# A change to a kernel

A Trainium2 kernel in raw Bass. Each change is traced through the code before it is run; then its result is given, and at the end why.

## The inputs

From the reference program:

~~~python
D_MODEL = 1024
BATCH = 1
SEQ = 256
DEPTH = 1
CHUNK = 64
Q_BLOCK = 128
SB_HEADS = 8
SB_HEAD_DIM = 64
DA_HEADS = 4
DA_HEAD_DIM = 64
SB_WIDTH = SB_HEADS * SB_HEAD_DIM
DA_WIDTH = DA_HEADS * 2 * DA_HEAD_DIM
IN_WIDTH = 3 * SB_WIDTH + 3 * DA_WIDTH
N_BRANCH = 2
ROPE_THETA = 500000.0
ROPE_DIM = DA_HEAD_DIM // 4
D_FF = ((8 * D_MODEL // 3 + 255) // 256) * 256
EPS = 1e-6
NEG_INF = -1e30
DEPTH_2 = 2
N_A = DEPTH_2 // 2
N_B = DEPTH_2 - N_A
RMS_EPS = 1e-6
FOX_HEADS = 16
FOX_HEAD_DIM = D_MODEL // FOX_HEADS
FOX_WIDTH = FOX_HEADS * FOX_HEAD_DIM
MLA_HEADS = 16
MLA_NOPE = 64
MLA_ROPE = 32
MLA_V = 64
KV_RANK = 4 * MLA_V
Q_RANK = 12 * MLA_V
ROPE_THETA_2 = 10000.0
D_FF_2 = ((8 * D_MODEL // 3 + 255) // 256) * 256
_drawn_inputs = setup_inputs
def setup_inputs(seed=0):
    out = dict(first_inputs(seed))
    for name, value in second_inputs(seed + 1).items():
        if name != "x":
            out[name + "_2"] = value
    return out
def setup_inputs(seed=0):
    import zlib
    import numpy as np
    out = dict(_drawn_inputs(seed))
    spreads = {}
    factors = {'g_q': 4.433,
     'g_k': 5.702,
     'lam_q1': 8.0,
     'lam_k2': 2.751,
     'g_sub': 4.644,
     'b_gate': 8.0,
     'g_ffn': 3.568,
     'attn_norm_2': 6.24,
     'ffn_norm_2': 3.477,
     'kv_norm_2': 8.0,
     'ckv_norm_2': 8.0,
     'cq_norm_2': 8.0,
     'final_norm_2': 2.785}
    for name, (base, spread) in spreads.items():
        noise = np.random.default_rng([zlib.crc32(name.encode()), seed]).standard_normal(out[name].shape)
        drawn = base * np.exp(spread * noise) if base else spread * noise
        out[name] = __import__('jax').numpy.asarray(drawn.astype(out[name].dtype))
    for name, factor in factors.items():
        out[name] = (out[name] * factor).astype(out[name].dtype)
    return out
~~~

## The kernel

This version passes the check below. Parts that the changes do not touch are left out, as marked.

~~~python
from contextlib import ExitStack
import numpy as np
import concourse.bass as bass
from concourse import mybir
P = 128
TOK = 256
D = 1024
NC = D // P
DFF = ((8 * D // 3 + 255) // 256) * 256
NG = DFF // 256
# ... lines 11 to 16 stand in the diff
NORMS = 7
LAMBDA_INIT = 0.2
TWO_PI = (6.28125, 0.0019350051879882812, 3.0199157663e-07)
SB, DA, GATE, BRANCH, WOUT, FFN1 = 0, 12, 24, 40, 48, 56
FOX = FFN1 + 6 * NG
FOXO = FOX + 24
FFN2 = FOXO + 8
DQ = FFN2 + 6 * NG
# ... lines 25 to 32 left out
V_BGATE = 64
# ... lines 34 to 37 left out
V_GSUB = 90
V_LAM = 91
V_BF = V_LAM + 256
V_WF = V_BF + 16
V_END = V_WF + 128
# ... lines 43 to 53 left out
C_COLS = 2304
C_END = 2307
# ... lines 56 to 59 left out
def trunk(nc, xT_d, slab_d, vec_d, con_d, pos_d, out_d):
    f32, f32r, i32 = mybir.dt.float32, mybir.dt.float32r, mybir.dt.int32
    ALU, ACT = mybir.AluOpType, mybir.ActivationFunctionType
    with ExitStack() as ctx:
        def sb(name, shape, dt=f32):
            return ctx.enter_context(nc.sbuf_tensor(name, shape, dt))
        def sem(name):
            return ctx.enter_context(nc.semaphore(name))
        stage = sb("stage", [P, SLOTS, SLAB])
        w_hi = sb("w_hi", [P, SLOTS, SLAB], f32r)
        w_lo = sb("w_lo", [P, SLOTS, SLAB], f32r)
        xT = sb("xT", [P, NC, TOK])
        a_pair = sb("a_pair", [P, NC, 2 * TOK], f32r)
        a_hi, a_lo = a_pair[:, :, 0:TOK], a_pair[:, :, TOK:2 * TOK]
        arena = sb("arena", [P, 10240])
        arena_r = sb("arena_r", [P, 8192], f32r)
        vec = sb("vec", [P, V_END])
        con = sb("con", [P, C_END])
# ... lines 78 to 82 left out
        pos = sb("pos", [P, TOK], i32)
        o_raw = sb("o_raw", [P, 2, TOK])
        forget = sb("forget", [P, 96])
# ... lines 86 to 89 left out
        soft_t = sb("soft_t", [P, 2, 384])
        tmp = sb("tmp", [P, 6, TOK])
        small = sb("small", [P, 64])
        bank = [ctx.enter_context(nc.psum_tensor(f"bank{i}", [P, 512], f32)) for i in range(8)]
        def span(t, a, n):
            return t[:, a:a + n]
# ... lines 96 to 98 left out
        sb_v = span(arena, 2048, 1024).rearrange("p (t n) -> p t n", t=2)
        da_q, da_k = chunks(arena, 3072, 4), chunks(arena, 4096, 4)
        da_v = span(arena, 5120, 1024).rearrange("p (t n) -> p t n", t=2)
        gates = chunks(arena, 6144, 16)
        fox_q, fox_k = chunks(arena, 0, 8), chunks(arena, 2048, 8)
        fox_v = span(arena, 4096, 2048).rearrange("p (t n) -> p t n", t=2)
        mla_q, mla_k = chunks(arena, 0, 16), chunks(arena, 4096, 16)
        mla_v = span(arena, 8192, 2048).rearrange("p (t n) -> p t n", t=2)
        eps_v = span(arena, 8192, TOK)
        k_rope = span(arena, 3840, TOK)
# ... lines 109 to 113 left out
        sp_hi, sp_lo = (span(arena_r, at, 1024).rearrange("p (e n) -> p e n", e=2) for at in (4096, 5120))
        tri = span(arena_r, 6144, 2 * P)
        pick = sb("pick", [P, HEADS], f32r)
        decay = span(arena_r, 6144, TOK)
# ... lines 118 to 121 left out
        wf = span(vec, V_WF, 128).rearrange("p (k h) -> p k h", h=HEADS)
        wf_split = sb("wf_split", [P, NC, 32], f32r)
        wf_hi, wf_lo = wf_split[:, :, 0:16], wf_split[:, :, 16:32]
        ident = span(con, C_ID, P)
        ones = span(con, C_ONES, P)
        eps = span(con, C_COLS, 1)
        lam_sum, lam_exp, neg_lam, g_sub, neg_b = (small[:, 0:2], small[:, 2:4], small[:, 4:5], small[:, 5:6],
# ... lines 129 to 135 stand in the diff
        bhi_ready, blo_ready = sem("bhi_ready"), sem("blo_ready")
        sum_done, r_ready, col_done, col_ready = sem("sum_done"), sem("r_ready"), sem("col_done"), sem("col_ready")
        qk_taken, v_taken = sem("qk_taken"), sem("v_taken")
        z_done, z_log, z_masked, incl_done, a_exp, a_masked, sbo_done, sbo_hi, sbo_lo = (
            sem(n) for n in ("z_done", "z_log", "z_masked", "incl_done", "a_exp", "a_masked",
                             "sbo_done", "sbo_hi", "sbo_lo"))
        g_taken, g_scaled, g_ready, branch_taken = (sem(n) for n in ("g_taken", "g_scaled", "g_ready", "branch_taken"))
        pair_sq, pair_sum, pair_r, pair_n, pair_ready = (
            sem(n) for n in ("pair_sq", "pair_sum", "pair_r", "pair_n", "pair_ready"))
        rot_done = [sem(f"rot_done{i}") for i in range(2)]
        lam_ready, lamx_ready, lamc_ready = sem("lam_ready"), sem("lamx_ready"), sem("lamc_ready")
        ds_done, ds_taken, ds_exp, dp_ready, dt_done, dt_taken, do_done, do_taken, dms_done, dr_ready, \
            dn_ready, do_hi, do_lo = (
                sem(n) for n in ("ds_done", "ds_taken", "ds_exp", "dp_ready", "dt_done", "dt_taken", "do_done",
                                 "do_taken", "dms_done", "dr_ready", "dn_ready", "do_hi", "do_lo"))
        mix_ready, mhi_ready, mlo_ready = sem("mix_ready"), sem("mhi_ready"), sem("mlo_ready")
        acc_done = sem("acc_done")
        low_taken, gu_taken, gu_scaled, silu_ready, up_taken, ff_made, ffhi_ready, fflo_ready = (
            sem(n) for n in ("low_taken", "gu_taken", "gu_scaled", "silu_ready", "up_taken", "ff_made", "ffhi_ready",
                             "fflo_ready"))
        wf_ready, wfhi_ready, f_done, f_abs, f_log, f_ready, c_done, pick_ready, chi_ready, decay_ready = (
            sem(n) for n in ("wf_ready", "wfhi_ready", "f_done", "f_abs", "f_log", "f_ready", "c_done", "pick_ready",
                             "chi_ready", "decay_ready"))
        s_done, s_taken, p_exp, p_ready, t_done, t_taken, o_done, o_hi, o_lo = (
            sem(n) for n in ("s_done", "s_taken", "p_exp", "p_ready", "t_done", "t_taken", "o_done", "o_hi", "o_lo"))
        epsv_ready, latms_ready, lathi_ready, latlo_ready, latsum_done, latr_ready, latcol_done, latcol_ready = (
            sem(n) for n in ("epsv_ready", "latms_ready", "lathi_ready", "latlo_ready", "latsum_done", "latr_ready", "latcol_done",
                             "latcol_ready"))
        uq_taken, rq_ready, uk_taken, uv_taken, rope_ready, krope_ready = (
            sem(n) for n in ("uq_taken", "rq_ready", "uk_taken", "uv_taken", "rope_ready", "krope_ready"))
        fin_made = sem("fin_made")
        trig_arg, trig_ready = sem("trig_arg"), sem("trig_ready")
        out_ready, fin_squared, fin_added, fin_gained = (sem(n) for n in ("out_ready", "fin_squared", "fin_added", "fin_gained"))
        sq_made, sq_added, sq_first = sem("sq_made"), sem("sq_added"), sem("sq_first")
        silu_scaled, trig_signed = sem("silu_scaled"), sem("trig_signed")
        pick_clear = sem("pick_clear")
        swap_clear, sine_signed = sem("swap_clear"), sem("sine_signed")
        tri_made, pad_clear, sp_high, sp_low = (sem(n) for n in ("tri_made", "pad_clear", "sp_high", "sp_low"))
        dve_step, act_step = sem("dve_step"), sem("act_step")
        def soft_scale(g):
            return 0.125 if g < HEADS else 96.0 ** -0.5
        def latent(i):
            if i < 6:
                return span(vec, V_CQ + i, 1), cq_hi[:, i, :], cq_lo[:, i, :]
            return span(vec, V_CKV + i - 6, 1), ckv_hi[:, i - 6, :], ckv_lo[:, i - 6, :]
        def lat_bank(i):
            return half((4, 0, 1, 2)[i % 4], 0)
        def gain(m, c):
            return span(vec, V_GAIN + 8 * m + c, 1)
        def half(b, i):
            return bank[b][:, i * TOK:(i + 1) * TOK]
        def acc(n):
            return half(n // 2, n % 2)
        QK_BANK, V_BANK = (4, 0, 1, 2), 3
        def qk_half(J, c):
            if J > 4 and c == 0:
                return half(2, 1)
            return half(QK_BANK[c], 0)
# ... lines 194 to 200 left out
        def da_pair(p):
            return span(arena, (3072, 4096)[p % 2] + 2 * TOK * (p // 2), 2 * TOK)
        def da_swapped(p):
            return tmp[:, 2 * (p % 2):2 * (p % 2) + 2, :]
        def kv_banks(e):
            return ((0, 1), (2, 3), (5, 6), (0, 1))[e]
        def uq_out(h):
            return half((4, 0, 1, 2)[h % 4], 0)
        def add_index(m):
            return 7 * m + (6 if m > 4 else 0)
        outT, gained, squared = chunks(arena, 0, 8), chunks(arena, 2048, 8), chunks(arena, 4096, 8)
        OUT_PARTS = ((0, 1), (1, 2), (3, 2), (5, 2), (7, 1))
# ... lines 213 to 227 stand in the diff
            def ffn_loads(base):
                for n in range(base, base + 5):
                    load(n, n)
                with sp.Fori(0, NG - 1) as i:
                    for c, shift in enumerate((1, 1, -2, 0, 0, 0)):
                        n = base + 5 + c
                        sp.wait_ge(lo_made, i * SLOTS + (n + 1 - SLOTS))
                        sp.dma_start(stage[:, n % SLOTS, :],
                                     slab_d[bass.ds(i * SLOTS + (n + shift), 1)].rearrange("a p n -> p (a n)")
                                     ).then_inc(loaded[n % SLOTS], 16)
                load(base + 6 * NG - 1, base + 6 * NG - 1)
            def swap_halves(p):
                sp.wait_ge(pair_n, p + 1)
                if p == 0:
                    sp.wait_ge(swap_clear, 1)
                if p >= 2:
                    sp.wait_ge(pair_ready, p - 1)
                x = da_pair(p).rearrange("p (c t) -> p c t", t=TOK)
                for head in (0, 64):
                    for to, at in ((head, head + 8), (head + 8, head)):
                        sp.dma_start(da_swapped(p)[to:to + 8, :, :], x[at:at + 8, :, :]).then_inc(rot_done[p % 2], 16)
# ... lines 249 to 261 left out
            for i, (c, count) in enumerate(OUT_PARTS[:-1]):
                sp.wait_ge(out_ready, i + 1)
                sp.dma_start(out_d[:, c:c + count, :], outT[:, c:c + count, :]).then_inc(out_done, 16)
            sp.wait_ge(out_done, 16 * len(OUT_PARTS))
        @block.tensor
        def _(pe):
            def mm(out, lhsT, rhs, start):
                return nc.tensor.matmul(out, lhsT, rhs, start=start, stop=True, skip_group_check=True)
            def by_weights(slot, col, out, x_hi, x_lo, start):
                hi, lo = w_hi[:, slot, col:col + P], w_lo[:, slot, col:col + P]
                mm(out, hi, x_hi, start)
                mm(out, hi, x_lo, False)
                return mm(out, lo, x_hi, False)
            def by_tokens(hi, lo, out, x_hi, x_lo, start):
                mm(out, x_hi, hi, start)
# ... lines 277 to 283 stand in the diff
                        return mm(outs[i], w_hi[:, slot, w], a_lo[:, k, :], False)
                    mm(outs[i], w_hi[:, slot, w], a_hi[:, k, :], k == 0)
# ... lines 286 to 295 stand in the diff
                for ins in last:
                    ins.then_inc(slab_done, 1)
            def column_slab(n, slot, out, hi=a_hi, lo=a_lo, kv=False):
                pe.wait_ge(lo_made, n + 1)
                for k in range(NC):
                    if kv:
                        pe.wait_ge(blo_ready, k + 1)
                    last = by_weights(slot, k * P, out, hi[:, k, :], lo[:, k, :], k == 0)
                last.then_inc(slab_done, 1)
            def row_slab(n, slot, x_hi, x_lo, first, free={}):
                pe.wait_ge(lo_made, n + 1)
                for c in range(NC):
                    if c in free:
                        pe.wait_ge(*free[c])
                    last = by_weights(slot, c * P, acc(c), x_hi, x_lo, first and c % 2 == 0)
                last.then_inc(slab_done, 1)
            def last_rows(n, xs, hi_ready, lo_ready, head=4):
# ... lines 313 to 316 left out
                x_hi, x_lo = xs[1]
                pe.wait_ge(*lo_ready[0])
                pe.wait_ge(lo_made, n + 1)
# ... lines 320 to 322 left out
                pe.wait_ge(lo_made, n + 2)
                for c in range(head):
                    mm(acc(c), w_hi[:, s1, c * P:c * P + P], x_hi, False)
                    mm(acc(c), w_lo[:, s1, c * P:c * P + P], x_hi, False)
                pe.wait_ge(*lo_ready[1])
                for c in range(head):
                    ended(c, mm(acc(c), w_hi[:, s1, c * P:c * P + P], x_lo, False))
                for c in range(head, NC):
                    for j, slot in enumerate((s0, s1)):
                        last = by_weights(slot, c * P, acc(c), *xs[j], False)
                        if c == NC - 1:
                            last.then_inc(slab_done, 1)
                    ended(c, last)
            def norm_sum(m):
                pe.wait_ge(in_con, 16)
                pe.wait_ge(sq_added, add_index(m) + 7)
                mm(half(7, 0), ones, sumsq[:, :], True).then_inc(sum_done, 1)
            def norm_cols(source, ready, count, out, done):
                pe.wait_ge(ready, count)
                for t in range(2):
                    last = mm(out[:, t:t + 1], source[0:1, t * P:(t + 1) * P], con[0:1, C_ONES:C_ONES + 1], True)
                last.then_inc(done, 1)
            def qkv_slab(J, c, n, m):
                slot = n % SLOTS
                if c < 4:
                    if J:
# ... lines 349 to 356 stand in the diff
                if J and c == 4:
                    pe.wait_ge(v_taken, J)
                for k in range(4):
                    w = slice(k * TOK, (k + 1) * TOK)
                    for t in range(2):
                        x = (slice(None), 4 * (c - 4) + k, slice(t * P, t * P + P))
                        last = by_tokens(w_hi[:, slot, w], w_lo[:, slot, w], half(V_BANK, t), a_hi[x], a_lo[x],
                                         c == 4 and k == 0 and t == 0)
                last.then_inc(slab_done, 1)
            def sb_scores(c):
# ... lines 367 to 369 left out
                rows = (slice(0, 64), slice(64, 128))
                for e, r in enumerate(rows):
                    mm(bank[6 + e][:, 0:256], sb_k[r, c, 0:P], sb_q[r, c, :], True)
                for e, r in enumerate(rows):
                    mm(bank[6 + e][:, 256:384], sb_k[r, c, P:TOK], sb_q[r, c, P:TOK], False).then_inc(z_done, 1)
            def sb_between(c):
# ... lines 376 to 378 left out
                for e in range(2):
                    b = bank[6 + e]
                    pe.wait_ge(sp_low, 2 * c + e + 1)
                    for part in (sp_hi, sp_lo):
                        mm(b[:, 0:384], tri[:, 0:P], part[:, e, 0:384], False)
                    for part in (sp_hi, sp_lo):
                        last = mm(b[:, 128:384], tri[:, P:2 * P], part[:, e, 256:512], False)
                    last.then_inc(incl_done, 1)
            def values(v, h, dim, probs, out):
                mm(out[:, 0:TOK], v[:, 0, h * dim:(h + 1) * dim], probs[:, 0:256], True)
                return mm(out[:, P:TOK], v[:, 1, h * dim:(h + 1) * dim], probs[:, 256:384], False)
            def pair_values(v, c, out, done):
                at = [(v[:, :, (2 * c + e) * 64:(2 * c + e + 1) * 64], out[64 * e:64 * e + 64, :]) for e in range(2)]
                for e, (w, o) in enumerate(at):
                    mm(o[:, 0:TOK], w[:, 0, :], soft_t[:, e, 0:256], True)
                for e, (w, o) in enumerate(at):
                    mm(o[:, P:TOK], w[:, 1, :], soft_t[:, e, 256:384], False).then_inc(done, 1)
# ... lines 396 to 401 left out
            def da_norm_sum(p):
# ... lines 403 to 405 left out
                mm(bank[0][:, :], con[:, C_PAIR:C_PAIR + P], sq[:, :], True).then_inc(pair_sum, 1)
# ... lines 407 to 424 left out
            def da_values(h):
# ... lines 426 to 431 left out
                values(da_v, h, 128, soft_t[:, h % 2, :], half(5, 0)).then_inc(do_done, 1)
            def da_out_sum(h):
                pe.wait_ge(do_taken, h + 1)
                mm(half(1, 0), ones, sq[:, 0:TOK], True).then_inc(dms_done, 1)
# ... lines 436 to 493 left out
            def wide_slab(n, slot, out):
                pe.wait_ge(lo_made, n + 1)
# ... lines 496 to 522 left out
            def ffn(f, base):
# ... lines 524 to 526 left out
                first_column_slabs(base, [half(4, 0), half(5, 0)], 2 * f + 1)
# ... lines 528 to 534 left out
                    ffn_round(f, base, i)
                ffn_round(f, base, NG - 1, last=True)
            def rows_out(base, xs, hi_ready, lo_ready, free={}, head=4):
                for c in range(NC - 2):
                    pe.wait_ge(*lo_ready(c))
                    row_slab(base + c, (base + c) % SLOTS, *xs(c), c == 0, {} if c else free)
                    attend(base + c)
# ... lines 542 to 554 stand in the diff
                    n = DA + 6 * (J - 2) + c
                    qkv_slab(J, c, n, 0)
                    attend(n)
            for c in range(16):
                n = GATE + c
                if c >= 2:
                    pe.wait_ge(g_taken, c - 1)
                else:
# ... lines 563 to 567 left out
            for s in range(8):
# ... lines 569 to 578 left out
                pe.wait_ge(lo_made, n + 1)
# ... lines 580 to 588 left out
            for J in range(4, 8):
                for c in range(6):
                    n = FOX + 6 * (J - 4) + c
                    qkv_slab(J, c, n, 2)
# ... lines 593 to 617 left out
            for i in range(9):
# ... lines 619 to 629 left out
                if i == 6:
                    pe.wait_ge(sq_added, add_index(5) - 1)
                    pe.wait_ge(epsv_ready, 1)
                    mm(half(7, 0), ones, sumsq[:, :], True).then_inc(latsum_done, 1)
            pe.wait_ge(latlo_ready, 8)
            for e in range(4):
                m, banks = UK + e, kv_banks(e)
                pe.wait_ge(lo_made, m + 1)
# ... lines 638 to 651 left out
                if e == 0:
                    pe.wait_ge(sq_added, add_index(5))
                    pe.wait_ge(latr_ready, 1)
                    mm(half(7, 0), ones, sumsq[:, :], True).then_inc(latsum_done, 1)
                if e == 1:
                    norm_cols(rKV, latr_ready, 2, bank[7][:, 256:258], latcol_done)
            for s in range(12):
# ... lines 659 to 661 left out
                pe.wait_ge(lo_made, n + 1)
# ... lines 663 to 686 left out
        def _(act):
# ... lines 688 to 692 left out
            def split_hi(n, slot, turn):
                act.wait_ge(loaded[slot], 16 * (turn + 1))
                nc.scalar.activation(w_hi[:, slot, :], stage[:, slot, :], ACT.Copy).then_inc(hi_made, 1)
# ... lines 696 to 713 left out
            def squares(m, chunks_):
                for c in chunks_:
                    if c == 0:
                        nc.scalar.activation(sumsq[:, :], xT[:, c, :], ACT.Square).then_inc(sq_first, 1)
                    else:
                        square(xT[:, c, :], add_index(m) + c - 1)
            def norm_start(m):
                for c in range(NC):
                    act.wait_ge(x_ready, 8 * (m - 1) + c + 1)
                    nc.scalar.activation(a_hi[:, c, :], xT[:, c, :], ACT.Copy, scale=gain(m, c)
                                         ).then_inc(ahi_ready, 1)
                    squares(m, (c,))
# ... lines 726 to 728 left out
            def v_out(J, v, n):
                act.wait_ge(slab_done, n + 1)
                act.wait_ge(col_ready, 1 if J < 4 else 2)
                j = J % 2 if J < 4 else J - 4
                for t in range(2):
                    last = nc.scalar.activation(v[:, t, j * TOK:(j + 1) * TOK], half(V_BANK, t), ACT.Copy,
                                                scale=r_col[:, t:t + 1])
                last.then_inc(v_taken, 1)
            def latent_split(i):
# ... lines 738 to 745 left out
                nc.scalar.activation(hi, raw, ACT.Copy, scale=g).then_inc(lathi_ready, 1)
# ... lines 747 to 752 left out
            def sb_high(c):
                for e in range(2):
# ... lines 755 to 757 left out
                    nc.scalar.activation(sp_hi[:, e, 0:384], soft_p[:, e, :], ACT.Copy).then_inc(sp_high, 1)
            def sb_exp(c):
                for e in range(2):
                    act.wait_ge(incl_done, 2 * c + e + 1)
                    nc.scalar.activation(soft_t[:, e, :], bank[6 + e][:, 0:384], ACT.Exp).then_inc(a_exp, 1)
            def sb_out(c):
                act.wait_ge(sbo_done, 2 * c + 2)
                nc.scalar.activation(oa_hi[:, c, :], half(5, 0), ACT.Copy).then_inc(sbo_hi, 1)
# ... lines 766 to 773 left out
            def da_turned(h):
                act.wait_ge(dt_done, h + 1)
                nc.scalar.activation(soft_t[:, h % 2, :], bank[0][:, 0:384], ACT.Copy).then_inc(dt_taken, 1)
# ... lines 777 to 780 left out
            def da_out_norm(h):
                act.wait_ge(dms_done, h + 1)
                inverse_rms(tmp[:, 4, :], half(1, 0), P).then_inc(dr_ready, 1)
            def da_out(h):
                act.wait_ge(dn_ready, h + 1)
                nc.scalar.activation(ob_hi[:, h, :], tmp[:, 5, :], ACT.Copy).then_inc(do_hi, 1)
            def exps(g):
                act.wait_ge(s_taken, g + 1)
                for t, cols in enumerate((slice(0, 128), slice(128, 384))):
                    i = 2 * (g % 2) + t
                    last = nc.scalar.activation(soft_p[:, g % 2, cols], soft_s[:, g % 2, cols], ACT.Exp,
                                                scale=soft_scale(g), bias=s_neg[:, i:i + 1],
                                                accum_out=s_sum[:, i:i + 1])
                last.then_inc(p_exp, 1)
            def turned(g):
                act.wait_ge(t_done, g + 1)
                nc.scalar.activation(soft_t[:, g % 2, :], bank[7][:, 0:384], ACT.Copy).then_inc(t_taken, 1)
            def out_hi(k):
                act.wait_ge(o_done, 2 * k + 2)
                nc.scalar.activation((fo_hi if k < 8 else mo_hi)[:, k % 8, :], half(5, 0), ACT.Copy).then_inc(o_hi, 1)
# ... lines 801 to 825 left out
            def silu(q, p, scaled, count):
                act.wait_ge(scaled, count)
                nc.scalar.activation(tmp[:, 2 + p, :], tmp[:, p, :], ACT.Silu).then_inc(silu_ready, 1)
            def ff_high(q, p):
                act.wait_ge(ff_made, q + 1)
                nc.scalar.activation(ff_hi[:, p, :], tmp[:, 4 + p, :], ACT.Copy).then_inc(ffhi_ready, 1)
            def low_out(n, i):
                act.wait_ge(slab_done, n + 1)
                nc.scalar.activation(low[:, i, :], half(4 + (0, 2, 1, 3)[i], 1), ACT.Copy).then_inc(low_taken, 1)
            def ffn_first(f, base):
                q = 22 * f
                for c in range(5):
# ... lines 838 to 855 left out
                    split_hi(n + SLOTS, n % SLOTS, n // SLOTS + 1)
            def ffn_round(f, base, i, last=False):
                for c in range(5 if last else 6):
# ... lines 859 to 869 left out
                    if not last or n + SLOTS < NSLAB:
                        act.wait_ge(slab_done, n + 1)
                        split_hi(n + SLOTS, slot, i + (base - 1 + c) // SLOTS + 1)
            def ffn(f, base):
                ffn_first(f, base)
                with act.Fori(1, NG - 1) as i:
                    ffn_round(f, base, i)
                ffn_round(f, base, NG - 1, last=True)
                nc.scalar.preload_act_table_set("natural_log_exp_and_others")
            def after_rows(base, m):
                norm_start(m)
# ... lines 881 to 900 stand in the diff
            for n in range(DA, GATE):
                if n == DA:
                    nc.scalar.activation(tri, con[:, C_TRI:C_TRI + 2 * P], ACT.Copy).then_inc(tri_made, 1)
                    act.wait_ge(lam_ready, 1)
                    nc.scalar.activation(lam_exp, lam_sum, ACT.Exp).then_inc(lamx_ready, 1)
                if n - 1 in SB_AT:
                    sb_high(SB_AT[n - 1])
# ... lines 908 to 911 left out
            def gates_out(c):
# ... lines 913 to 915 left out
                nc.scalar.activation(x, x, ACT.Exp, scale=-1.0).then_inc(g_ready, 2)
            for c in range(16):
                n = GATE + c
                if 1 <= c < 5:
# ... lines 920 to 922 left out
                    inverse_rms(tmp[:, 4:6, :].rearrange("p c t -> p (c t)"), bank[0][:, :], 64
# ... lines 924 to 947 left out
            for n in range(FOX, FOXO):
# ... lines 949 to 953 left out
                if n == FOX + 4:
                    act.wait_ge(f_abs, 1)
                    log1p_exp(forget[:, 32:64]).then_inc(f_log, 1)
# ... lines 957 to 1011 left out
            for c in range(NC):
                act.wait_ge(x_ready, 8 * 5 + c + 1)
                nc.scalar.activation(squared[:, c, :], xT[:, c, :], ACT.Square).then_inc(fin_squared, 1)
                for i in {5: (0,), 7: (6, 7)}.get(c, ()):
                    nc.scalar.activation(gained[:, i, :], xT[:, i, :], ACT.Copy, scale=gain(6, i)).then_inc(fin_made, 1)
# ... lines 1017 to 1019 left out
            nc.scalar.dma_start(out_d[:, c:c + count, :], outT[:, c:c + count, :]).then_inc(out_done, 16)
        @block.vector
        def _(dve):
# ... lines 1023 to 1027 left out
            def times(out, a, b):
                return nc.vector.tensor_tensor(out, a, b, ALU.mult)
            def minus_abs(out, x):
                return nc.vector.scalar_tensor_tensor(out, x, -1.0, x, ALU.mult, ALU.min)
            def minus_hi(out, a, hi):
                return nc.vector.tensor_tensor(out, a, hi.bitcast(f32), ALU.subtract)
            def split_lo(n, slot):
                dve.wait_ge(hi_made, n + 1)
                minus_hi(w_lo[:, slot, :], stage[:, slot, :], w_hi[:, slot, :]).then_inc(lo_made, 1)
            def next_lo(n):
                if n + SLOTS - LAG < NSLAB:
                    split_lo(n + SLOTS - LAG, (n - LAG) % SLOTS)
            def scaled_lo(out, x, g, hi):
                return nc.vector.scalar_tensor_tensor(out, x, g, hi.bitcast(f32), ALU.mult, ALU.subtract)
            def acc_ready(m, c, last_slab):
                if c < NC - 2:
                    dve.wait_ge(acc_done, 3 * (m - 1) + c // 2 + 1)
                else:
                    dve.wait_ge(slab_done, last_slab + 1)
            def residual(m, c, last_slab):
                acc_ready(m, c, last_slab)
                nc.vector.tensor_tensor(xT[:, c, :], xT[:, c, :], acc(c), ALU.add).then_inc(x_ready, 1)
            def norm_start(m, last_slab):
                def low(c):
# ... lines 1052 to 1059 stand in the diff
            def column(m, count):
                dve.wait_ge(col_done, count)
                nc.vector.tensor_copy(r_col[:, :], bank[7][:, 256:258]).then_inc(col_ready, 1)
            def qk_out(J, c, n):
                q, k = ((sb_q, sb_k), (da_q, da_k), (fox_q, fox_k), (fox_q, fox_k))[J // 2]
                of, i = divmod(c, 2) if J < 4 else (c % 2, c // 2)
                chunk = 2 * (J % 2 if J < 4 else J - 4) + i
                src = qk_half(J, c)
                dve.wait_ge(slab_done, n + 1)
                dve.wait_ge(r_ready, 1 if J < 4 else 3)
                if c < 2 and J < 2:
                    nc.vector.scalar_tensor_tensor(q[:, chunk, :], src, 0.125, rB[:, :], ALU.mult, ALU.mult
# ... lines 1072 to 1074 left out
            def sb_softplus(c):
                for e in range(2):
                    dve.wait_ge(z_log, 2 * c + e + 1)
                    chain(nc.vector.scalar_tensor_tensor(soft_p[:, e, :], bank[6 + e][:, 0:384], 0.0,
                                                         soft_s[:, e, :], ALU.max, ALU.add))
                    own = soft_p[:, e, :].rearrange("p (b t) -> p b t", t=P)[:, 0:3:2, :]
                    below = con[:, C_TRI:C_TRI + P].unsqueeze(1).to_broadcast([P, 2, P])
                    nc.vector.scalar_tensor_tensor(own, below, 1.0, own, ALU.add, ALU.mult).then_inc(z_masked, 1)
                for e in range(2):
                    dve.wait_ge(sp_high, 2 * c + e + 1)
                    minus_hi(sp_lo[:, e, 0:384], soft_p[:, e, :], sp_hi[:, e, 0:384]).then_inc(sp_low, 1)
            def sb_out(c):
                dve.wait_ge(sbo_hi, c + 1)
                minus_hi(oa_lo[:, c, :], half(5, 0), oa_hi[:, c, :]).then_inc(sbo_lo, 1)
            def masked_max(i, b, mask, s, cols):
                return nc.vector.tensor_tensor_reduce(
                    out=s[:, cols], in0=b[:, cols], in1=con[:, mask + cols.start:mask + cols.stop], scale=1.0,
                    scalar=-3.0e38, op0=ALU.add, op1=ALU.max, accum_out=s_max[:, i:i + 1])
            TILES = (slice(0, 128), slice(128, 384))
            def da_max(h):
# ... lines 1095 to 1101 left out
                nc.vector.tensor_scalar(s_neg[:, 0:4], s_max[:, 0:4], -0.125, None, ALU.mult).then_inc(ds_taken, 1)
# ... lines 1103 to 1121 left out
            def da_out_low(h):
                dve.wait_ge(do_hi, h + 1)
                minus_hi(ob_lo[:, h, :], tmp[:, 5, :], ob_hi[:, h, :]).then_inc(do_lo, 1)
# ... lines 1125 to 1142 left out
            def out_low(k):
                hi, lo = (fo_hi, fo_lo) if k < 8 else (mo_hi, mo_lo)
                dve.wait_ge(o_hi, k + 1)
                minus_hi(lo[:, k % 8, :], half(5, 0), hi[:, k % 8, :]).then_inc(o_lo, 1)
# ... lines 1147 to 1181 left out
            def gate(q, p, lows):
                both_halves(tmp[:, p, :], 4 + 2 * p, p, lows + 1).then_inc(gu_taken, 1)
                dve.wait_ge(gu_taken, q + 1)
                times(tmp[:, p, :], tmp[:, p, :], rB[:, :]).then_inc(gu_scaled, 1)
            def plain_gate(n, q):
                dve.wait_ge(slab_done, n + 1)
                times(tmp[:, 0, :], half(4, 0), rB[:, :]).then_inc(gu_taken, 1)
            def silu_out(q, p):
                dve.wait_ge(silu_ready, q + 1)
                times(tmp[:, p, :], tmp[:, 2 + p, :], rB[:, :]).then_inc(silu_scaled, 1)
            def up(q, p, lows, ups):
                both_halves(tmp[:, 4 + p, :], 5 + 2 * p, 2 + p, lows + 2).then_inc(up_taken, 1)
                dve.wait_ge(up_taken, ups + 1)
                dve.wait_ge(silu_scaled, q + 1)
                times(tmp[:, 4 + p, :], tmp[:, 4 + p, :], tmp[:, p, :]).then_inc(ff_made, 1)
# ... lines 1197 to 1201 left out
            def ff_low(q, p):
                dve.wait_ge(ffhi_ready, q + 1)
                minus_hi(ff_lo[:, p, :], tmp[:, 4 + p, :], ff_hi[:, p, :]).then_inc(fflo_ready, 1)
# ... lines 1205 to 1220 left out
            def ffn_round(f, base, i, last=False):
                def round_lo(c):
                    n = base - 1 + 6 * i + c
                    if not last or n + SLOTS - LAG < NSLAB:
                        split_lo(n + SLOTS - LAG, (base - 1 + c - LAG) % SLOTS)
# ... lines 1226 to 1238 left out
                    ff_low(q, p)
            def ffn(f, base):
                ffn_first(f, base)
                with dve.Fori(1, NG - 1) as i:
                    ffn_round(f, base, i)
                ffn_round(f, base, NG - 1, last=True)
                if f < 2:
# ... lines 1246 to 1270 stand in the diff
            minus_hi(wf_lo, wf, wf_hi).then_inc(wf_ready, 1)
            sign, sine = small[:, 6:7], con[:, C_SIN:C_SIN + TOK]
            nc.vector.tensor_tensor_reduce(out=tmp[:, 4, 0:P], in0=con[:, C_ROT:C_ROT + P], in1=con[:, C_NEG:C_NEG + P],
                                           scale=1.0, scalar=0.0, op0=ALU.mult, op1=ALU.add, accum_out=sign
                                           ).then_inc(sine_signed, 1)
            dve.wait_ge(sine_signed, 1)
            nc.vector.tensor_scalar(sine, sine, sign, None, ALU.mult).then_inc(sine_signed, 1)
            for n in range(DA, GATE):
                attend_first(n)
                if n == DA:
                    dve.wait_ge(lamx_ready, 1)
                    chain(nc.vector.tensor_tensor(neg_lam, lam_exp[:, 1:2], lam_exp[:, 0:1], ALU.subtract))
                    chain(nc.vector.tensor_scalar(neg_lam, neg_lam, -LAMBDA_INIT, None, ALU.add))
# ... lines 1284 to 1287 left out
            def normed_pair(p):
                x = da_pair(p)
                dve.wait_ge(pair_r, p + 1)
                nc.vector.scalar_tensor_tensor(x, x, span(vec, V_GQ + p % 2, 1),
                                               tmp[:, 4:6, :].rearrange("p c t -> p (c t)"), ALU.mult, ALU.mult
                                               ).then_inc(pair_n, 1)
            def rotated_pair(p):
                x, r = da_pair(p).rearrange("p (c t) -> p c t", t=TOK), da_swapped(p)
                sin, cos = (con[:, at:at + TOK].unsqueeze(1).to_broadcast([P, 2, TOK]) for at in (C_SIN, C_COS))
# ... lines 1297 to 1300 left out
                nc.vector.tensor_tensor(x, x, r, ALU.add).then_inc(pair_ready, 1)
# ... lines 1302 to 1336 left out
            dve.wait_ge(in_pos, 16)
# ... lines 1338 to 1347 left out
            nc.vector.tensor_scalar(arg[0:32, :], arg[0:32, :], 1.5707964, None, ALU.add).then_inc(trig_arg, 1)
# ... lines 1349 to 1351 left out
            for n in range(FOX, FOXO):
                attend_first(n)
                J, c = 4 + (n - FOX) // 6, (n - FOX) % 6
# ... lines 1355 to 1365 left out
                if n == FOX + 4:
# ... lines 1367 to 1375 left out
                    minus_abs(forget[:, 32:64], forget[:, 0:32]).then_inc(f_abs, 1)
# ... lines 1377 to 1388 left out
            def key_value_low(c):
                dve.wait_ge(bhi_ready, c + 1)
                scaled_lo(b_lo[:, c, :], xT[:, c, :], gain(7, c), b_hi[:, c, :]).then_inc(blo_ready, 1)
# ... lines 1392 to 1394 left out
            for i in range(9):
# ... lines 1396 to 1403 left out
                for j in {0: (), 1: (0, 1), 8: ()}.get(i, (i,)):
                    g, hi, lo = latent(j)
                    dve.wait_ge(lathi_ready, j + 1)
                    scaled_lo(lo, lat_bank(j), g, hi).then_inc(latlo_ready, 1)
# ... lines 1408 to 1458 left out
            def add_squares(c, out):
                dve.wait_ge(fin_squared, c + 2)
                nc.vector.tensor_tensor(out, squared[:, c, :], squared[:, c + 1, :], ALU.add).then_inc(fin_added, 1)
            for c in range(NC):
                residual(6, c, NSLAB - 1)
# ... lines 1464 to 1467 left out
            for c in range(1, 6):
                dve.wait_ge(x_ready, 8 * 5 + c + 1)
                nc.vector.tensor_scalar(gained[:, c, :], xT[:, c, :], gain(6, c), None, ALU.mult).then_inc(fin_gained, 1)
# ... lines 1471 to 1477 left out
        def _(pool):
            def below(t):
                t = t.rearrange("p (b t) -> p b t", b=3)[:, 0:3:2, :]
                return nc.gpsimd.affine_select(out=t, in_=t, compare_op=ALU.is_gt, fill=0.0, base=0,
                                               pattern=[[0, 2], [1, P]], channel_multiplier=-1)
            def add_squares(start, count, first):
                pool.wait_ge(sq_first, first)
                for i in range(start, start + count):
                    pool.wait_ge(sq_made, i + 1)
                    if i:
# ... lines 1488 to 1493 stand in the diff
                nc.gpsimd.memset(part[:, :, 384:512].bitcast(f32), 0.0).then_inc(pad_clear, 1)
            for c in range(4):
                for e in range(2):
                    pool.wait_ge(a_exp, 2 * c + e + 1)
                    below(soft_t[:, e, :]).then_inc(a_masked, 1)
            for m in range(1, 5):
                add_squares(add_index(m), 7, m + 1)
                if m == 1:
                    pool.wait_ge(slab_done, WOUT + NC)
# ... lines 1503 to 1511 left out
def _constants():
    con = np.zeros((P, C_END), np.float32)
    p, f = np.arange(P)[:, None], np.arange(P)[None, :]
    con[:, C_ID:C_ID + P] = p == f
    con[:, C_ONES:C_ONES + P] = 1
    con[:, C_PAIR:C_PAIR + P] = p // 64 == f // 64
    half = ROPE_DIM // 2
    for m in range(P):
        if m % 64 < half:
            con[m + half, C_ROT + m] = -1
        elif m % 64 < ROPE_DIM:
            con[m - half, C_ROT + m] = 1
    con[:, C_TRI:C_TRI + P] = -1.0 * (p >= f)
    con[:, C_NEG:C_NEG + P] = -1
    con[:, C_TRIF:C_TRIF + P] = -8.0 * (p <= f)
    con[:, C_TRIF + P:C_TRIF + TOK] = -8
    for at, seen in ((C_MCHUNK, f // 64 <= p // 64), (C_MCAUSAL, f <= p)):
        for b in (0, 2):
            con[:, at + b * P:at + (b + 1) * P] = np.where(seen, 0, -1e30)
# ... lines 1531 to 1539 left out
    con[64:, C_COLS + 1] = np.tile(inv, 4)
    con[64:, C_COLS + 2] = np.repeat([1, 1, -1, 1], 16)
    return con
def _slabs(a):
    def blocks(w, k, n):
        return w.reshape(k, P, n).transpose(1, 0, 2).reshape(P, k * n)
    def cols(w, n0):
# ... lines 1547 to 1583 left out
def _vectors(a):
# ... lines 1585 to 1590 left out
    wf = a["fox_w_in_2"][0][:, 3072:].reshape(NC, P, 16).transpose(1, 0, 2).reshape(P, 128)
# ... lines 1592 to 1614 left out
~~~

## The check

Each version is built for the chip and then run in the instruction-level simulator with its race detector on. The run must end, and the outputs must be finite and agree with the reference within bounds. A version can fail by a data race, a semaphore race, a deadlock, NaN or inf, wrong values, a read of memory that it has not written, or a refusal by the build. The simulator fills memory that was never written with NaN and refuses most reads of bytes that still belong to an earlier tile. The race detector takes semaphore waits and drains, with what follows from them, as order. Queue order serves between TensorE's matmuls and transposes, except in the row-tile case below; on another engine it does not order a compute instruction's write after an earlier compute instruction's read, whatever the distance. It also counts as data races, when nothing orders them, two engines on one PSUM bank and 32-partition quadrant, reads included; two matmuls from different row tiles of one tiling mode into one bank and quadrant; and two Pool instructions in which different Q7 cores both read or both write the same 16 partitions, the cores being counted from each operand's start partition. A wait on an engine's compute instruction covers its earlier compute instructions. Most reads of SBUF or PSUM bytes last written under another tensor's name are refused, padding included.

## Change 1, to the kernel above

~~~diff
--- before.py
+++ after.py
@@ -11,6 +11,8 @@
 SLAB = 1024
 SLOTS = 6
 LAG = 2
+HALF = SLAB // 2
+WARM = 6
 EPS = 1e-6
 ROPE_DIM = 16
 HEADS = 16
@@ -129,7 +131,9 @@
                                                    small[:, 48:64])
         s_max, s_neg, s_sum, s_inv = small[:, 8:16], small[:, 16:24], small[:, 24:32], small[:, 32:40]
         in_x = [sem(f"in_x{i}") for i in range(4)]
-        in_vec, in_con, in_pos, out_done = (sem(n) for n in ("in_vec", "in_con", "in_pos", "out_done"))
+        in_gain, in_vec, in_con, in_pos, out_done = (sem(n) for n in ("in_gain", "in_vec", "in_con", "in_pos", "out_done"))
+        in_half, half_hi, half_lo = ([sem(f"{n}{i}") for i in range(2)] for n in ("in_half", "half_hi", "half_lo"))
+        warm_ready = sem("warm_ready")
         loaded = [sem(f"loaded{i}") for i in range(SLOTS)]
         hi_made, lo_made, slab_done = sem("hi_made"), sem("lo_made"), sem("slab_done")
         x_ready, ahi_ready, alo_ready = sem("x_ready"), sem("ahi_ready"), sem("alo_ready")
@@ -213,15 +217,38 @@
         block = ctx.enter_context(nc.Block())
         @block.sync
         def _(sp):
-            for n in range(SLOTS):
+            def x_in(i):
+                sp.dma_start(xT[:, 2 * i:2 * i + 2, :], xT_d[:, 2 * i:2 * i + 2, :]).then_inc(in_x[i], 16)
+            def half_in(n, second):
+                if second:
+                    sp.dma_start(stage[:, n, HALF:SLAB], slab_d[n, :, HALF:SLAB]).then_inc(loaded[n], 16)
+                else:
+                    sp.dma_start(stage[:, n, 0:HALF], slab_d[n, :, 0:HALF]).then_inc(in_half[n], 16)
+            def first_load(n):
                 sp.dma_start(stage[:, n, :], slab_d[n]).then_inc(loaded[n], 16)
-                if n == 0:
-                    sp.dma_start(vec[:, :], vec_d).then_inc(in_vec, 16)
-                    for i in range(4):
-                        sp.dma_start(xT[:, 2 * i:2 * i + 2, :], xT_d[:, 2 * i:2 * i + 2, :]).then_inc(in_x[i], 16)
-                if n == 4:
-                    sp.dma_start(con[:, :], con_d).then_inc(in_con, 16)
-                    sp.dma_start(pos[:, :], pos_d).then_inc(in_pos, 16)
+            sp.dma_start(vec[:, 0:V_BGATE], vec_d[:, 0:V_BGATE]).then_inc(in_gain, 16)
+            half_in(0, False)
+            x_in(0)
+            half_in(1, False)
+            x_in(1)
+            sp.wait_ge(in_half[0], 16)
+            half_in(0, True)
+            sp.wait_ge(in_x[0], 16)
+            x_in(2)
+            sp.wait_ge(in_half[1], 16)
+            half_in(1, True)
+            sp.wait_ge(in_x[1], 16)
+            x_in(3)
+            sp.wait_ge(loaded[0], 16)
+            first_load(2)
+            sp.wait_ge(in_x[2], 16)
+            first_load(3)
+            sp.wait_ge(in_x[3], 16)
+            first_load(4)
+            first_load(5)
+            sp.dma_start(con[:, :], con_d).then_inc(in_con, 16)
+            sp.dma_start(vec[:, V_BGATE:], vec_d[:, V_BGATE:]).then_inc(in_vec, 16)
+            sp.dma_start(pos[:, :], pos_d).then_inc(in_pos, 16)
             def load(n, at):
                 sp.wait_ge(lo_made, n + 1 - SLOTS)
                 sp.dma_start(stage[:, n % SLOTS, :], slab_d[at]).then_inc(loaded[n % SLOTS], 16)
@@ -277,7 +304,13 @@
                 mm(out, x_lo, hi, False)
                 return mm(out, x_hi, lo, False)
             def first_column_slabs(n, outs, m):
-                pe.wait_ge(lo_made, n + len(outs))
+                if n:
+                    pe.wait_ge(lo_made, n + len(outs))
+                def made(i, k):
+                    if n == 0 and k == 0:
+                        pe.wait_ge(half_lo[i], 1)
+                    if n == 0 and k == NC // 2:
+                        pe.wait_ge(lo_made, i + 1)
                 def product(i, k, low):
                     slot, w = (n + i) % SLOTS, slice(k * P, k * P + P)
                     if low:
@@ -286,10 +319,12 @@
                     mm(outs[i], w_lo[:, slot, w], a_hi[:, k, :], False)
                 for k in range(NC + 1):
                     if k < NC:
+                        made(0, k)
                         pe.wait_ge(ahi_ready, 8 * m + k + 1)
                         product(0, k, False)
                     if k:
                         if len(outs) == 2:
+                            made(1, k - 1)
                             product(1, k - 1, False)
                         pe.wait_ge(alo_ready, 8 * m + k)
                         last = [product(i, k - 1, True) for i in range(len(outs))]
@@ -349,8 +384,8 @@
                         pe.wait_ge(qk_taken, 4 * J + c - 3)
                     first = J in (0, 4) and c == 0
                     if first:
-                        first_column_slabs(n, [half(QK_BANK[i], 0) for i in range(2 if J else 1)], m)
-                    elif J != 4 or c != 1:
+                        first_column_slabs(n, [half(QK_BANK[i], 0) for i in range(2)], m)
+                    elif J not in (0, 4) or c != 1:
                         column_slab(n, slot, qk_half(J, c))
                     return
                 pe.wait_ge(lo_made, n + 1)
@@ -542,13 +577,16 @@
                 for n in range(base + NC - 2, base + NC + 2):
                     attend(n)
                 last_rows(base + NC - 2, *([of(NC - 2), of(NC - 1)] for of in (xs, hi_ready, lo_ready)), head)
+            pe.wait_ge(warm_ready, 1)
+            for _ in range(WARM):
+                mm(half(7, 0), soft_t[:, 0, 0:P], soft_t[:, 0, 0:TOK], True)
             for J in range(2):
                 for c in range(6):
                     n = SB + 6 * J + c
                     qkv_slab(J, c, n, 0)
-                    if n == 3:
+                    if n == 4:
                         norm_sum(0)
-                    if n == 4:
+                    if n == 5:
                         norm_cols(rB, r_ready, 1, bank[7][:, 256:258], col_done)
             for J in range(2, 4):
                 for c in range(6):
@@ -881,20 +919,31 @@
                 for n in (base + NC - 2, base + NC - 1):
                     next_hi(n)
             nc.scalar.preload_act_table_set("natural_log_exp_and_others")
-            split_hi(0, 0, 0)
-            act.wait_ge(in_vec, 16)
-            for c in range(NC):
-                if c % 2 == 0:
-                    act.wait_ge(in_x[c // 2], 16)
+            def half_split_hi(n, second):
+                cols = slice(HALF, SLAB) if second else slice(0, HALF)
+                act.wait_ge(loaded[n] if second else in_half[n], 16)
+                nc.scalar.activation(w_hi[:, n, cols], stage[:, n, cols], ACT.Copy
+                                     ).then_inc(hi_made if second else half_hi[n], 1)
+            def x_hi(c):
                 nc.scalar.activation(a_hi[:, c, :], xT[:, c, :], ACT.Copy, scale=gain(0, c)).then_inc(ahi_ready, 1)
-            for n, cs in ((1, (0, 1)), (2, (2, 3, 4)), (3, (5, 6, 7)), (4, ()), (5, ())):
+            half_split_hi(0, False)
+            act.wait_ge(in_gain, 16)
+            for c in range(0, NC, 2):
+                act.wait_ge(in_x[c // 2], 16)
+                x_hi(c)
+                x_hi(c + 1)
+                if c < 6:
+                    half_split_hi((1, 0, 1)[c // 2], c > 0)
+            for n, cs in ((2, ()), (3, (0, 1, 2)), (4, (3, 4, 5)), (5, (6, 7))):
                 split_hi(n, n, 0)
                 squares(0, cs)
-            nc.scalar.activation(wf_hi, wf, ACT.Copy).then_inc(wfhi_ready, 1)
             for n in range(DA):
-                if n == 0:
+                if n == 1:
                     act.wait_ge(in_con, 16)
                     norm_end(0)
+                if n == 8:
+                    act.wait_ge(in_vec, 16)
+                    nc.scalar.activation(wf_hi, wf, ACT.Copy).then_inc(wfhi_ready, 1)
                 if n % 6 == 5:
                     v_out(n // 6, sb_v, n)
                 next_hi(n)
@@ -1052,8 +1101,7 @@
                     dve.wait_ge(ahi_ready, 8 * m + c + 1)
                     scaled_lo(a_lo[:, c, :], xT[:, c, :], gain(m, c), a_hi[:, c, :]).then_inc(alo_ready, 1)
                 for c in range(NC):
-                    if m:
-                        residual(m, c, last_slab)
+                    residual(m, c, last_slab)
                     if c:
                         low(c - 1)
                 low(NC - 1)
@@ -1246,25 +1294,42 @@
                     norm_start(2 * f + 2, base + 6 * NG - 1)
                     next_lo(base + 6 * NG - 2)
                     next_lo(base + 6 * NG - 1)
-            split_lo(0, 0)
-            dve.wait_ge(in_vec, 16)
-            norm_start(0, None)
-            for n in range(1, SLOTS - LAG):
+            def half_split_lo(n, second):
+                cols = slice(HALF, SLAB) if second else slice(0, HALF)
+                if second:
+                    dve.wait_ge(hi_made, n + 1)
+                else:
+                    dve.wait_ge(half_hi[n], 1)
+                minus_hi(w_lo[:, n, cols], stage[:, n, cols], w_hi[:, n, cols]).then_inc(lo_made if second else half_lo[n], 1)
+            def x_lo(c):
+                dve.wait_ge(ahi_ready, c + 1)
+                scaled_lo(a_lo[:, c, :], xT[:, c, :], gain(0, c), a_hi[:, c, :]).then_inc(alo_ready, 1)
+            half_split_lo(0, False)
+            for c in range(0, NC, 2):
+                x_lo(c)
+                x_lo(c + 1)
+                if c < 6:
+                    half_split_lo((1, 0, 1)[c // 2], c > 0)
+            for n in range(2, SLOTS - LAG):
                 split_lo(n, n)
-            for e in range(2):
-                q, k = (span(vec, V_LAM + 128 * e + 64 * i, 64) for i in range(2))
-                last = nc.vector.tensor_tensor_reduce(out=forget[:, 0:64] if e else tmp[:, 4, 0:64], in0=q, in1=k, scale=1.0,
-                                                      scalar=0.0, op0=ALU.mult, op1=ALU.add,
-                                                      accum_out=lam_sum[:, e:e + 1])
-            last.then_inc(lam_ready, 1)
-            nc.vector.tensor_scalar(g_sub, span(vec, V_GSUB, 1), 1.0 - LAMBDA_INIT, None, ALU.mult)
+            def lambdas():
+                dve.wait_ge(in_vec, 16)
+                for e in range(2):
+                    q, k = (span(vec, V_LAM + 128 * e + 64 * i, 64) for i in range(2))
+                    last = nc.vector.tensor_tensor_reduce(out=forget[:, 0:64] if e else o_raw[:, 0, 0:64], in0=q, in1=k, scale=1.0,
+                                                          scalar=0.0, op0=ALU.mult, op1=ALU.add,
+                                                          accum_out=lam_sum[:, e:e + 1])
+                last.then_inc(lam_ready, 1)
+                nc.vector.tensor_scalar(g_sub, span(vec, V_GSUB, 1), 1.0 - LAMBDA_INIT, None, ALU.mult)
             for n in range(DA):
-                if n == 2:
+                if n == 3:
                     for c in range(4):
                         qk_out(0, c, c)
                 next_lo(n)
-                if n == 3:
+                if n == 4:
                     column(0, 1)
+                if n == 8:
+                    lambdas()
                 if n >= 6 and n % 6 < 4:
                     qk_out(n // 6, n % 6, n)
             dve.wait_ge(wfhi_ready, 1)
@@ -1488,6 +1553,7 @@
                         pool.wait_ge(sq_added, i)
                     nc.gpsimd.tensor_tensor(sumsq[:, :], sumsq[:, :], sq[:, (i % 2) * TOK:(i % 2 + 1) * TOK],
                                             ALU.add).then_inc(sq_added, 1)
+            nc.gpsimd.memset(soft_t[:, 0, 0:TOK], 0.0).then_inc(warm_ready, 1)
             add_squares(0, 7, 1)
             nc.gpsimd.memset(tmp[:, 0:4, :], 0.0).then_inc(swap_clear, 1)
             for part in (sp_hi, sp_lo):
~~~

### Trace

1. Hunks in order.
 - Constants: HALF = 512, WARM = 6.
 - Semaphores: in_gain, in_half[2], half_hi[2], half_lo[2], warm_ready.
 - SP prologue: `vec` loads as columns 0:64 and 64:, slabs 0 and 1 load in halves, and waits pace the other loads.
 - `first_column_slabs`: the lo_made wait is skipped at n = 0 and replaced by `made`.
 - `qkv_slab`: J = 0 now pairs slabs 0 and 1 on banks 4 and 0.
 - PE: six warm matmuls into bank 7; norm_sum moves to n = 4 and norm_cols to n = 5.
 - ACT prologue: half splits interleaved with `x_hi`, squares moved, norm_end at n = 1, wf_hi at n = 8.
 - DVE: norm_start always runs residual; the prologue is rewritten; lambdas at n = 8 use `o_raw`; qk_out at n = 3 and column at n = 4.
 - Pool: memset of `soft_t[:, 0, 0:TOK]`.

2. Do the loads fill every byte, with clean counts? Slab 0 gets `stage[:, 0, 0:HALF]` on in_half[0] and `HALF:SLAB` on loaded[0], and slab 1 likewise. Slabs 2 to 5 load whole. So loaded[0..5] each receive one 16. Slab 6 is split by ACT at turn 1, which waits for loaded[0] >= 32, that is 16 from the second half plus 16 from `load(6)`. `load` waits lo_made >= 1, by which time ACT has consumed the first 16, so two DMAs are never in flight on one semaphore. The Trainium skill's DMA page warns about exactly that sharing. in_half[n] has a single DMA. SP's own waits name only SP's earlier DMAs, so this prologue cannot block on another engine.

3. ACT prologue by hand: half 0 of slab 0 (half_hi[0] = 1), wait in_gain.
 - c = 0: wait in_x[0], x_hi(0), x_hi(1), `half_split_hi(1, False)`.
 - c = 2: x_hi(2), x_hi(3), then (0, True) waits loaded[0], giving hi_made = 1.
 - c = 4: x_hi(4), x_hi(5), then (1, True), giving hi_made = 2.
 - c = 6: x_hi(6), x_hi(7), giving ahi_ready = 8.
 Then split_hi 2, 3, 4, 5 makes hi_made 6. The squares sets (0,1,2), (3,4,5), (6,7) cover all eight chunks once, with c = 0 first on sq_first. hi_made rises in slab order, as `dve.wait_ge(hi_made, n + 1)` needs.

4. DVE prologue: half 0 of slab 0 after half_hi[0]; x_lo(0), x_lo(1); half 0 of slab 1; x_lo(2), x_lo(3); slab 0 second half after hi_made 1 (lo_made 1); x_lo(4), x_lo(5); slab 1 second half after hi_made 2 (lo_made 2); x_lo(6), x_lo(7); slabs 2 and 3 (lo_made 4). DVE waits on neither in_x nor a vector load here. It reads `xT` and `gain(0, c)` after `ahi_ready >= c + 1`, which ACT raises after in_gain and in_x[c // 2]. That order follows through the wait. `load(6)` overwrites stage slot 0 only after lo_made 1; that DVE instruction followed hi_made 1, so both engines' reads of both halves are covered.

5. Can PE read a weight half too soon? At k = 0, `made(0, 0)` waits half_lo[0]. At k = 1, `made(1, 0)` waits half_lo[1]. Chunks 0 to 3 lie in columns 0:512. At k = 4, made(0, 4) waits lo_made 1; at k = 5, made(1, 4) waits lo_made 2. At k = 8 only product(1, 7) and the low products remain, with alo_ready 8. w_hi is covered because DVE waited for ACT's half before each lo. ACT and DVE wait on nothing from PE in the prologue, so there is no cycle. Both `last` entries increment slab_done, making 2; c = 1 is skipped by `J not in (0, 4)`, so slab 1 is counted once. Slab 2 then makes 3. The two outputs start in different banks, so neither start flag clears the other's bits.

6. Could the moved norm deadlock? PE runs slabs 2 to 4, needing lo_made 5, which is DVE's `next_lo(0)` on hi_made 5 from the prologue. PE then runs norm_sum: in_con, and sq_added 7 from Pool. ACT at n = 0 runs next_hi(0) for slab 6 (its body is left out); at n = 1 it waits in norm_end for the sum. DVE passes n = 1 (slab 5) and n = 2 (slab 6, hi_made 7 from ACT's n = 0), then at n = 3 waits r_ready. PE reached norm_sum with neither needed. Slab 5 needs lo_made 6, already made. norm_cols waits r_ready.
 DVE's next_lo(4) handles slab 8 and needs hi_made 9, ACT's next_hi(2). Then `column(0, 1)` runs, and ACT's v_out at n = 5 waits col_ready. PE slab 6 waits qk_taken 1 from DVE's n = 3. Each wait has an earlier source, so the queues advance. A middle trip, n = 8: DVE takes slab 12 with hi_made 13 from ACT's next_hi(6), then in_vec, which SP has already issued. At n = 12 ACT waits lam_ready, raised at DVE's n = 8. The chain ends cleanly.

7. Bank 7: warm matmuls, norm_sum and norm_cols are all PE, where queue order serves. ACT's read sits between sum_done and r_ready, which PE waits on before norm_cols. DVE's column read follows col_done. Later scores write bank 7; their wait lines are left out, but the qk outputs they consume come after column on DVE. Banks 4, 0, 1, 2 are read only after slab_done, and J = 1 writes them after qk_taken.

8. Is the warm operand written? Pool's memset is its first instruction, and PE waits warm_ready. Operands are [128,128] and [128,256] fp32 with a 1 KiB output, legal in one bank. Pool writes SBUF only. The later writer of soft_t, `sb_exp`, waits incl_done, a later PE instruction that covers the warm reads and, through them, the memset. Zeros stay finite, and norm_sum restarts with start True.

9. Split `vec`: columns 0:64 must hold the gains. `gain(7, c)` ends at V_GAIN + 63; V_GAIN's line is left out, though V_BGATE = 64 fits eight groups from zero. The rest is read by lambdas after in_vec, by wf_hi on ACT after in_vec, and by wf_lo after wfhi_ready. Both engines' later reads, such as V_GQ, come after those waits.

10. `con`: ACT waits in_con at n = 1 before its first printed use. DVE's sine work follows r_ready, so it follows in_con. PE waits in_con itself.

11. Lambda scratch: `o_raw[:, 0, 0:64]` replaces tmp[:, 4]. It has 256 columns per row, so the shape fits. lam_ready on the second reduce covers the first; ACT answers lamx_ready and DVE waits for it at n = 12, ahead of the DA-phase work. The other uses of o_raw are left out. tmp[:, 0:4], cleared by Pool, is not involved. `forget` is reused only from FOX.

12. The unconditional `residual` could break m = 0, but the only m = 0 call is removed; the remaining printed call, `norm_start(2 * f + 2, ...)`, has m above zero.

13. Weighing: no race, cycle or unwritten read was found. The riskiest new access is PE's read of half-written slabs, closed by `pe.wait_ge(half_lo[i], 1)` and `pe.wait_ge(lo_made, i + 1)`. The remaining doubt is the unseen uses of o_raw and V_GAIN. The forecast is that the version passes.

Verdict before the run: it passes the check (chance of passing: 88 in 100).

### Result

The version passed the check. It also gave the right result on a Trainium2 chip.

## Why change 1 passed

A near version failed with a data race:

~~~text
RaceCondition: Single-core race (core 0)
WRITE(tmp) without proper synchronization with prior op WRITE(tmp) which is DVE instruction #31, but this WRITE is only synchronized with DVE instructions through #25.
Prior Instruction I-7408 : DVE TENSOR_TENSOR_REDUCE wait:S[in_vec]>=16 out=[dt.float32@tmp_set+1024:[[1536, 128], [1, 64]], dt.float32@small_set:[[64, 128], [1, 1]]] in=[dt.float32@vec_set+91:[[491, 128], [1, 64]], dt.float32@vec_set+155:[[491, 128], [1, 64]], 0, 1] isa_opcode=174 verify=True op_name=TENSOR_TENSOR_REDUCE rd1_en=True subdim=0 shape=CustomDveShape.TTSS imm2=0.0 row=1 perf_max=0 stateful=False 
[cut]
~~~

From that version to this one:

~~~diff
--- before.py
+++ after.py
@@ -1317,5 +1317,5 @@
                 for e in range(2):
                     q, k = (span(vec, V_LAM + 128 * e + 64 * i, 64) for i in range(2))
-                    last = nc.vector.tensor_tensor_reduce(out=forget[:, 0:64] if e else tmp[:, 4, 0:64], in0=q, in1=k, scale=1.0,
+                    last = nc.vector.tensor_tensor_reduce(out=forget[:, 0:64] if e else o_raw[:, 0, 0:64], in0=q, in1=k, scale=1.0,
                                                           scalar=0.0, op0=ALU.mult, op1=ALU.add,
                                                           accum_out=lam_sum[:, e:e + 1])
~~~

The likeliest place to break was the moved lambda scratch. `lambdas()` now runs on DVE at n = 8, shortly before the sine reduce writes `out=tmp[:, 4, 0:P]`. The passing code sends the e = 0 scratch to `o_raw[:, 0, 0:64]`, so the two share no bytes.

The near version wrote `tmp[:, 4, 0:64]`, the message's `tmp_set+1024`. Counting DVE instructions gives 14 in the prologue, `next_lo(5)` as #25 and the first lambda reduce as #31. The second writer is cut from the message; it is likely the sine reduce. By then DVE's newest useful wait is hi_made 16 in `next_lo(11)`. That leads through ACT's split of slab 15 (`next_hi` body left out) to slab_done 10. PE's slab 9 waited lo_made 10, which is #25, exactly the message's bound. The wait on lamx_ready, which would cover #31, comes only at n == DA, after the sine write.

The message names no engine for the second write; if it is the sine reduce, DVE queue position alone did not order these two writes. In the kernel before the change the same scratch was written before the `range(DA)` loop, so later waits in that loop covered it. `forget[:, 0:64]` meets no printed DVE write before the lamx_ready wait.

The trace in hindsight. The forecast was right. Step 11 came nearest: it named the scratch swap, and checked its shape and the lam_ready and lamx_ready waits. It never compared `tmp[:, 4]` with the sine reduce's `out=tmp[:, 4, 0:P]`, and left the other uses of `o_raw` open.

Step 7 is false: "the qk outputs they consume come after column on DVE". The four J = 0 outputs come at n = 3 and `column(0, 1)` at n = 4.

Steps 6, 7, 9 and 11 rested partly on left-out lines. For the simulator and the chip run, the pass settles the doubts over V_GAIN and `o_raw`.

To carry over. When a DVE write to scratch is moved later, find the next write of the same bytes, even on DVE, and check that a wait between them reaches back to the moved instruction.
